# Transposing the forgetting-attention probabilities on the tensor engine instead of VectorE block transposes and DMA, with a new attention schedule

A Trainium2 kernel in raw Bass, reviewed for correctness before it was run.

## The reference

~~~python
import jax, jax.numpy as jnp
from jax import lax
import numpy as np
D_MODEL = 2048
BATCH = 1
SEQ = 256
DEPTH = 1
CHUNK = 64
HEAD_DIM = 64
N_HEADS_SWA = 16
N_KV_SWA = 4
N_HEADS_FOX = 16
WINDOW = 128
WINDOW_CHUNKS = WINDOW // CHUNK
Q_BLOCK = 128
ROPE_THETA = 10000.0
D_FF = 5632
CONV_W = 3
EPS = 1e-5
NEG_INF = -1e30
MIX_WIDTH = (N_HEADS_SWA + N_HEADS_FOX) * HEAD_DIM
SWA_Q = N_HEADS_SWA * HEAD_DIM
SWA_KV = N_KV_SWA * HEAD_DIM
FOX_W = N_HEADS_FOX * HEAD_DIM
IN_SPLITS = (SWA_Q, SWA_KV, SWA_KV, FOX_W, FOX_W, FOX_W, N_HEADS_FOX)
IN_WIDTH = SWA_Q + 2 * SWA_KV + 3 * FOX_W + N_HEADS_FOX
kernel_name = "hymba_swa_sink_fox_convffn"
def rms_norm(x, g):
    xf = x.astype(jnp.float32)
    y = xf * lax.rsqrt(jnp.mean(xf * xf, axis=-1, keepdims=True) + EPS)
    return (y * g.astype(jnp.float32)).astype(x.dtype)
def rope(x, pos):
    half = HEAD_DIM // 2
    inv_freq = 1.0 / (ROPE_THETA ** (jnp.arange(half, dtype=jnp.float32) * (2.0 / HEAD_DIM)))
    ang = pos.astype(jnp.float32)[:, None] * inv_freq[None, :]
    cos = jnp.cos(ang)[None, :, None, :]
    sin = jnp.sin(ang)[None, :, None, :]
    xf = x.astype(jnp.float32)
    x1, x2 = xf[..., :half], xf[..., half:]
    out = jnp.concatenate([x1 * cos - x2 * sin, x2 * cos + x1 * sin], axis=-1)
    return out.astype(x.dtype)
def swa_sink_attention(q, k, v, sinks):
    B, S = q.shape[0], q.shape[1]
    NC = S // CHUNK
    G = N_HEADS_SWA // N_KV_SWA
    qc = q.reshape(B, NC, CHUNK, N_KV_SWA, G, HEAD_DIM)
    kc = k.reshape(B, NC, CHUNK, N_KV_SWA, HEAD_DIM)
    vc = v.reshape(B, NC, CHUNK, N_KV_SWA, HEAD_DIM)
    def shift_chunks(a, j):
        return jnp.pad(a, ((0, 0), (j, 0), (0, 0), (0, 0), (0, 0)))[:, :NC]
    shifts = list(range(WINDOW_CHUNKS - 1, -1, -1))
    kb = jnp.concatenate([shift_chunks(kc, j) for j in shifts], axis=2)
    vb = jnp.concatenate([shift_chunks(vc, j) for j in shifts], axis=2)
    key_shift = jnp.asarray(np.repeat(np.array(shifts), CHUNK))
    valid = jnp.arange(NC)[:, None] >= key_shift[None, :]
    scale = 1.0 / float(np.sqrt(HEAD_DIM))
    s = jnp.einsum('bnqhgd,bnkhd->bnhgqk', qc, kb).astype(jnp.float32) * scale
    s = jnp.where(valid[None, :, None, None, None, :], s, NEG_INF)
    sink = sinks.astype(jnp.float32).reshape(N_KV_SWA, G)[None, None, :, :, None, None]
    m = jnp.maximum(jnp.max(s, axis=-1, keepdims=True), sink)
    p = jnp.exp(s - m)
    denom = jnp.sum(p, axis=-1, keepdims=True) + jnp.exp(sink - m)
    w = (p / denom).astype(v.dtype)
    o = jnp.einsum('bnhgqk,bnkhd->bnqhgd', w, vb)
    return o.reshape(B, S, N_HEADS_SWA * HEAD_DIM)
def forgetting_attention(q, k, v, log_f):
    B, S = q.shape[0], q.shape[1]
    NB = S // Q_BLOCK
    F = jnp.cumsum(log_f, axis=1).transpose(0, 2, 1)
    kt = k.transpose(0, 2, 1, 3)
    vt = v.transpose(0, 2, 1, 3)
    qb = q.reshape(B, NB, Q_BLOCK, N_HEADS_FOX, HEAD_DIM).transpose(1, 0, 3, 2, 4)
    Fq = F.reshape(B, N_HEADS_FOX, NB, Q_BLOCK).transpose(2, 0, 1, 3)
    key_pos = jnp.arange(S)
    scale = 1.0 / float(np.sqrt(HEAD_DIM))
    def block(args):
        qi, Fqi, i = args
        s = jnp.einsum('bhqd,bhkd->bhqk', qi, kt).astype(jnp.float32) * scale
        s = s + Fqi[..., None] - F[:, :, None, :]
        qpos = i * Q_BLOCK + jnp.arange(Q_BLOCK)
        mask = key_pos[None, :] <= qpos[:, None]
        s = jnp.where(mask[None, None], s, NEG_INF)
        p = jax.nn.softmax(s, axis=-1).astype(vt.dtype)
        return jnp.einsum('bhqk,bhkd->bhqd', p, vt)
    out = lax.map(block, (qb, Fq, jnp.arange(NB)))
    return out.transpose(1, 0, 3, 2, 4).reshape(B, S, N_HEADS_FOX * HEAD_DIM)
def conv_gated_ffn(h, w_up, conv_w, conv_b, w_down):
    S = h.shape[1]
    u = h @ w_up
    up = jnp.pad(u, ((0, 0), (CONV_W - 1, 0), (0, 0)))
    c = conv_b + sum(up[:, j:j + S] * conv_w[j] for j in range(CONV_W))
    gate, val = c[..., :D_FF], c[..., D_FF:]
    return (jax.nn.silu(gate) * val) @ w_down
def setup_inputs(seed: int = 0) -> dict:
    key = jax.random.key(seed)
    ks = jax.random.split(key, 14)
    f32 = jnp.float32
    x = jax.random.normal(ks[0], (BATCH, SEQ, D_MODEL), f32)
    norm_mix = 1.0 + 0.02 * jax.random.normal(ks[1], (DEPTH, D_MODEL), f32)
    w_in = jax.random.normal(ks[2], (DEPTH, D_MODEL, IN_WIDTH), f32) * D_MODEL ** -0.5
    sinks = 0.5 * jax.random.normal(ks[3], (DEPTH, N_HEADS_SWA), f32)
    b_f = jax.random.uniform(ks[4], (DEPTH, N_HEADS_FOX), f32, 1.0, 5.0)
    w_o = jax.random.normal(ks[5], (DEPTH, MIX_WIDTH, D_MODEL), f32) * MIX_WIDTH ** -0.5
    norm_ffn = 1.0 + 0.02 * jax.random.normal(ks[6], (DEPTH, D_MODEL), f32)
    w_up = jax.random.normal(ks[7], (DEPTH, D_MODEL, 2 * D_FF), f32) * D_MODEL ** -0.5
    conv_w = jax.random.normal(ks[8], (DEPTH, CONV_W, 2 * D_FF), f32) * CONV_W ** -0.5
    conv_b = 0.01 * jax.random.normal(ks[9], (DEPTH, 2 * D_FF), f32)
    w_down = jax.random.normal(ks[10], (DEPTH, D_FF, D_MODEL), f32) * D_FF ** -0.5
    norm_final = 1.0 + 0.02 * jax.random.normal(ks[11], (D_MODEL,), f32)
    return {"x": x, "norm_mix": norm_mix, "w_in": w_in, "sinks": sinks, "b_f": b_f,
            "w_o": w_o, "norm_ffn": norm_ffn, "w_up": w_up, "conv_w": conv_w,
            "conv_b": conv_b, "w_down": w_down, "norm_final": norm_final}
def reference(x, norm_mix, w_in, sinks, b_f, w_o, norm_ffn, w_up, conv_w, conv_b, w_down, norm_final):
    B, S = x.shape[0], x.shape[1]
    pos = jnp.arange(S)
    split_at = [int(v) for v in np.cumsum(IN_SPLITS)[:-1]]
    for l in range(DEPTH):
        h = rms_norm(x, norm_mix[l])
        proj = h @ w_in[l]
        qa, ka, va, qf, kf, vf, f_logit = jnp.split(proj, split_at, axis=-1)
        qa = rope(qa.reshape(B, S, N_HEADS_SWA, HEAD_DIM), pos)
        ka = rope(ka.reshape(B, S, N_KV_SWA, HEAD_DIM), pos)
        va = va.reshape(B, S, N_KV_SWA, HEAD_DIM)
        out_a = swa_sink_attention(qa, ka, va, sinks[l])
        qf = qf.reshape(B, S, N_HEADS_FOX, HEAD_DIM)
        kf = kf.reshape(B, S, N_HEADS_FOX, HEAD_DIM)
        vf = vf.reshape(B, S, N_HEADS_FOX, HEAD_DIM)
        log_f = jax.nn.log_sigmoid(f_logit.astype(jnp.float32) + b_f[l].astype(jnp.float32))
        out_b = forgetting_attention(qf, kf, vf, log_f)
        mixed = jnp.concatenate([out_a, out_b], axis=-1)
        x = x + mixed @ w_o[l]
        h = rms_norm(x, norm_ffn[l])
        x = x + conv_gated_ffn(h, w_up[l], conv_w[l], conv_b[l], w_down[l])
    return rms_norm(x, norm_final)
_drawn_inputs = setup_inputs
def setup_inputs(seed=0):
    import zlib
    import numpy as np
    out = dict(_drawn_inputs(seed))
    spreads = {}
    factors = {'norm_mix': 5.78, 'sinks': 8.0, 'norm_ffn': 3.85, 'conv_b': 8.0, 'norm_final': 2.909}
    for name, (base, spread) in spreads.items():
        noise = np.random.default_rng([zlib.crc32(name.encode()), seed]).standard_normal(out[name].shape)
        drawn = base * np.exp(spread * noise) if base else spread * noise
        out[name] = __import__('jax').numpy.asarray(drawn.astype(out[name].dtype))
    for name, factor in factors.items():
        out[name] = (out[name] * factor).astype(out[name].dtype)
    return out
~~~

## The kernel before

This version passed the check below.

Parts that the change does not touch are left out, as marked.

~~~python
import numpy as np
import concourse.bass as bass
from concourse import mybir
from contextlib import ExitStack
F32 = mybir.dt.float32
R32 = mybir.dt.float32r
ALU = mybir.AluOpType
ACT = mybir.ActivationFunctionType
AX = mybir.AxisListType
P = 128
D = 2048
S = 256
KB = D // P
MT = S // P
HD = 64
NKV = 4
NH = 16
F = 5632
FB = F // P
EPS = 1e-5
QSCALE = HD ** -0.5
COL_QA, COL_KA, COL_VA = 0, 1024, 1280
COL_QF, COL_KF, COL_VF, COL_F = 1536, 2560, 3584, 4608
RING = 4
WARM = 9
WARM_AGAIN = 6
LEAD = 3
TILE = 1024
VA_COLS = 256 + NH
SLOT = 4 * VA_COLS
QUADS = 4
UP_PAIRS = FB // 4
QUAD_STEPS = 8
UP_DVE_STEPS = 10
GROUPS = D // 512
DOWN_TILES = FB // 2
T_QUAD = 8
QUAD_TILES = 16
VALUE_TILES = tuple(range(12, 16))
T_WO = T_QUAD + QUADS * QUAD_TILES
PAIRS = KB // 2
T_UP = T_WO + GROUPS * PAIRS
UP_TILES = 8
T_DOWN = T_UP + UP_PAIRS * 2 * UP_TILES
OUT_CUTS = (0, 512, 1024, 1536, D)
LAST = RING
SUM_KT = tuple(range(4, 14))
PLAIN_KT = tuple(kt for kt in range(DOWN_TILES) if kt not in SUM_KT)
SUMS_AFTER = ((9, 10, 11, 13, 14, 15, 17, 18, 19, 20), (4, 5, 7, 8, 9, 10, 12, 13, 14, 15))
EXTRA = 2
COMBINE = {0: (0,), 1: (1, 2), 2: (3,), 3: (4,)}
# ... lines 52 to 61 left out
DOWN = down_plan()
DOWN_END = len(DOWN)
T_END = T_DOWN + DOWN_END
GROUP_END = [max(t for t, d in enumerate(DOWN) if d[0] == g) + 1 for g in range(2)]
SUMS_END = [max(t for t, d in enumerate(DOWN) if d[0] == g and d[1] == "sums") + 1 for g in range(2)]
# ... lines 67 to 75 left out
TSUMS = 2 * len(SUM_KT)
TSUM_TURNS = TSUMS // 2
TURN_DMAS = 10
assert TSUMS % 2 == 0
def turn_tile(turn, k):
    first, last = T_WO - 10, T_DOWN - 2
    return first + (turn * TURN_DMAS + k) * (last - first) // (TSUM_TURNS * TURN_DMAS)
WO_ORDER = [(0, 0), (0, 1), (0, 2), (0, 4), (0, 5), (0, 6), (1, 0), (1, 1), (1, 2), (1, 4),
            (0, 3), (0, 7), (1, 5), (1, 6), (1, 3), (1, 7)] + [(n, p) for n in (2, 3) for p in range(PAIRS)]
WO_LAST = [max(s for s, (g, _) in enumerate(WO_ORDER) if g == n) for n in range(GROUPS)]
WO_FIRST = [min(s for s, (g, _) in enumerate(WO_ORDER) if g == n) for n in range(GROUPS)]
BLOCK = 32
SIDE = P // BLOCK
TURN_TILES = (5, 5, 5, 4)
SQUARES_DONE = SIDE * SIDE
PARTS_A, PARTS_F = 16 * SIDE, 2 * 16 * SIDE
WO_TILES = len(WO_ORDER)
MOVES = {0: (0, 5), 1: (5, 9), 2: (9, 13), 3: (13, SIDE * SIDE)}
SUMS_AHEAD = 6
def step_of(j, v, per, c):
    return j * (2 * per) + (v * per + c)
def squares_of(n, s):
    after = s - WO_LAST[n]
    if not 0 <= after < TURN_TILES[n]:
        return ()
    return range(after * SQUARES_DONE // TURN_TILES[n], (after + 1) * SQUARES_DONE // TURN_TILES[n])
NEXT = QUAD_TILES
PE_SCORES = 13
SOFTMAX = 14
DVE_NORM_A = 15
ACT_EXP = {15: 0, NEXT: 1}
DVE_NORM = {NEXT: 0, NEXT + 1: 1}
TURN_A = NEXT
TURN = {NEXT + 1: 0, NEXT + 2: 1}
OUT_A = TURN_A + LEAD + RING
OUT = {s + LEAD + RING: p for s, p in TURN.items()}
PE_VALUES = NEXT + 7
EVACUATE = NEXT + 8
JOIN_VALUES = NEXT + 2
BIAS = 10
PARTED = (0, 2)
class Steps:
    def __init__(self, eng, sem):
        self.eng, self.sem, self.base, self.k, self.i, self.per = eng, sem, 0, 0, 0, 0
    def loop(self, i, first, per):
        self.base, self.k = self.base + self.k - first * per, 0
        self.i, self.per = i, per
    def end(self, passes_end):
        assert self.k == self.per, f"steps per pass: {self.k}"
        self.base, self.k, self.i, self.per = self.base + passes_end * self.per, 0, 0, 0
    def done(self, ins):
        ins.then_inc(self.sem, 1)
        self.k += 1
    def wait(self):
        self.eng.wait_ge(self.sem, self.i * self.per + (self.base + self.k))
class Sbuf:
    def __init__(self, nc):
# ... lines 133 to 139 left out
def program(nc, x, norm_mix, w_in, sinks, b_f, w_o, norm_ffn, w_up, conv_w, conv_b, w_down, norm_final,
            ident_c, tri_c, mask_b_c, cos_c, sin_c, out):
    ctx = ExitStack()
    with ctx:
        sbuf = Sbuf(nc)
        sb = sbuf.place
        def ps(name, shape):
            return ctx.enter_context(nc.psum_tensor(name, shape, F32))
        def sem(name):
            return ctx.enter_context(nc.semaphore(name))
# ... lines 150 to 254 left out
        vf_s, trig_s = sem("vf_s"), sem("trig_s")
        half_s, kq_s, evac_d, evac_a = sem("half_s"), sem("kq_s"), sem("evac_d"), sem("evac_a")
        ones_s = sem("ones_s")
        rms1_root, rms1_done, diag_done, rms1_ps, r1b_done = (sem(n) for n in (
            "rms1_root", "rms1_done", "diag_done", "rms1_ps", "r1b_done"))
        f_abs, f_ln, nlf_s, fcum_ps, fcum_s, nft_ps, nft_s, nft_out, bias_s = (sem(n) for n in (
            "f_abs", "f_ln", "nlf_s", "fcum_ps", "fcum_s", "nft_ps", "nft_s", "nft_out",
            "bias_s"))
        tri_s, kta_s, swap_s, krope_s, nsink_s, quad_s, fq_s = (sem(n) for n in (
            "tri_s", "kta_s", "swap_s", "krope_s", "nsink_s", "quad_s", "fq_s"))
        va_s, never_s, sa_s, sf_s, maxa_s, expa_s, read_s, negmax_s, exp_s, proba_s, prob_s = (sem(n) for n in (
            "va_s", "never_s", "sa_s", "sf_s", "maxa_s", "expa_s", "read_s", "negmax_s", "exp_s", "proba_s", "prob_s"))
        pt_s, d_pa, d_pf, pv_s, mixhi_s, mixlo_s = (sem(n) for n in ("pt_s", "d_pa", "d_pf", "pv_s", "mixhi_s", "mixlo_s"))
        y_s, yturn_s, yhi_s, ylo_s, ysq_s, y2_tot, y2_root, r2_s, r2_out, d_r2 = (sem(n) for n in (
            "y_s", "yturn_s", "yhi_s", "ylo_s", "ysq_s", "y2_tot", "y2_root", "r2_s", "r2_out", "d_r2"))
        pad_s, moved_s, moved_d, u_s, c0_s, conv_s, silu_s, gated_s, ghi_s, glo_s = (sem(n) for n in (
            "pad_s", "moved_s", "moved_d", "u_s", "c0_s", "conv_s", "silu_s", "gated_s", "ghi_s", "glo_s"))
        s_fp, shi_s, slo_s, first_s, comb_s = (sem(n) for n in (
            "s_fp", "shi_s", "slo_s", "first_s", "comb_s"))
        z_s, zsq_s, z_tot, z_root, z_rms, fin_a, fin_d, part_s, last_s = (sem(n) for n in (
            "z_s", "zsq_s", "z_tot", "z_root", "z_rms", "fin_a", "fin_d", "part_s", "last_s"))
        t13_dram = nc.dram_tensor("t13_dram", (TSUMS, P, TILE), F32).ap()
        t42_dram = nc.dram_tensor("t42_dram", (TSUMS, P, TILE), F32).ap()
        nft_dram = nc.dram_tensor("nft_dram", (NH, S), F32).ap()
        r2_dram = nc.dram_tensor("r2_dram", (MT, SIDE, BLOCK), F32).ap()
# ... lines 280 to 288 left out
            return raw[:, raw_slot(t)] if raw_slot(t) < RING else (raw_4, raw_5)[raw_slot(t) - RING]
        def act_both(k):
            return act_split[:, k].rearrange("p a n -> p (a n)")
        def side_by_side(slot):
            return split[:, slot].rearrange("p a n -> p (a n)")[:, 0:2 * TILE].rearrange("p (c a n) -> p c a n", c=4, a=2)
        def with_gates(t, slot):
            return t[:, slot].rearrange("p (c n) -> p c n", c=4)
        flat = prob[:]
        rows = flat[:, D:D + 5 * P].rearrange("p (j n) -> p j n", j=5)
        prob_a = flat[:, 0:1024].rearrange("p (i n) -> p i n", i=8)
        prob_f = flat[:, 1024:2560].rearrange("p (a b n) -> p a b n", a=2, b=2)
        turned_a = flat[:, 0:1024].rearrange("p (a h g x) -> p a h g x", a=SIDE, h=2, g=2)
        turned_f = flat[:, 1024:2560].rearrange("p (r a h t i) -> p r a h t i", r=2, a=SIDE, h=2, t=3)
        quarters = ((0, 8), (1024, 6), (1792, 6))
        y_turned = [flat[:, i * 1024:(i + 1) * 1024].rearrange("p (k n) -> p k n", k=4) for i in range(2)]
        vq = flat[:, 2688:2880].rearrange("p (k n) -> p k n", k=3)
        sc_a = sc_ps[:].rearrange("p h (i n) -> p (h i) n", i=4)
        eps = small[:, 0:1]
        ss1 = small[:, 2:4]
        root1 = small[:, 4:6]
        r1c = small[:, 6:8]
        ss3 = small[:, 8:16].rearrange("p (m g) -> p m g", m=2)
        part3 = small[:, 16:18]
        root3 = small[:, 18:20]
        r3 = small[:, 20:22]
        ss2 = small[:, 28:36].rearrange("p (m g) -> p m g", m=2)
# ... lines 315 to 320 left out
        def tap(j, b, n=1):
            return cst[:, bass.ds(32 + 88 * j + b, n)]
        block = ctx.enter_context(nc.Block())
        @block.sync
        def _(sp):
            def load_x(c):
                for m in range(MT):
                    sp.dma_start(nat[:, m, c * 512:(c + 1) * 512],
                                 x[0, m * P:(m + 1) * P, c * 512:(c + 1) * 512]).then_inc(d_x[c], 16)
            def load(t, slot, dst, src):
                sp.wait_ge(lo_done, t - (RING - 1))
                sp.dma_start(dst, src).then_inc(d_w[slot], 16)
            def blocks_out(part, q, landed):
                c0, n = quarters[part]
                sp.wait_ge(pt_s, q * 3 + (part + 1))
                for a in range(SIDE):
                    sp.dma_start(flat[:, c0 + a * n * BLOCK:c0 + (a + 1) * n * BLOCK],
                                 prob_t[a * BLOCK:(a + 1) * BLOCK, c0:c0 + n * P].rearrange("p (b x) -> p b x", b=SIDE)).then_inc(landed, 16)
            def attention(s, q):
                if s == OUT_A:
                    blocks_out(0, q, d_pa)
                if s in OUT:
                    blocks_out(1 + OUT[s], q, d_pf)
            def load_unit(j, n, col, attend):
                for kt in range(4):
                    load(j * QUAD_TILES + (T_QUAD + 4 * n + kt), kt, narrow(raw, kt), win[kt][:, :, bass.ds(col, 256)])
                    if attend:
                        attention(4 * n + kt + NEXT, j - 1)
            for kt in range(4):
                va_slot, ka_slot = 2 * kt % RING, (2 * kt + 1) % RING
                if kt == 0:
                    load_x(0)
                    sp.dma_start(rows[0:KB, 0], norm_mix.rearrange("a (b p) -> (a b) p", p=P)).then_inc(d_nrm, 16)
                if 2 * kt >= RING:
                    sp.wait_ge(lo_done, 2 * kt - (RING - 1))
                sp.dma_start(with_gates(raw, va_slot)[:, :, 0:256], win[kt][:, :, COL_VA:COL_VA + 256]).then_inc(d_w[va_slot], 16)
                sp.dma_start(with_gates(raw, va_slot)[:, :, 256:VA_COLS], win[kt][:, :, COL_F:COL_F + NH]).then_inc(d_w[va_slot], 16)
                if 2 * kt >= RING:
                    sp.wait_ge(lo_done, 2 * kt + 1 - (RING - 1))
                sp.dma_start(narrow(raw, ka_slot), win[kt][:, :, COL_KA:COL_KA + 256]).then_inc(d_w[ka_slot], 16)
                if kt < 3:
                    load_x(kt + 1)
            for dst, src in ((cos_t[:], cos_c), (sin_t[:], sin_c), (tri_f[:], tri_c), (mask_b[:], mask_b_c)):
                sp.dma_start(dst, src).then_inc(d_tab, 16)
            def quad(j, attend):
                for n, col in enumerate((COL_QA, COL_KF, COL_QF, COL_VF)):
                    load_unit(j, n, j * 256 + col, attend)
                    if n == 2:
                        sp.wait_ge(nft_out, 16)
                        sp.wait_ge(fcum_s, 1)
                        sp.wait_ge(trig_s, 2)
                        sp.dma_start(key_bias[:, bass.ds(j * 4, 4), P:384],
                                     nft_dram[bass.ds(j * 4, 4)].partition_broadcast(P)).then_inc(d_bias, 16)
# ... lines 374 to 384 left out
            for t, (g, kind, part, kt) in enumerate(DOWN):
                if t < RING:
                    sp.wait_ge(lo_done, T_DOWN + t - (RING - 1))
                elif raw_before(t):
                    sp.wait_ge(lo_done, T_DOWN + raw_before(t)[-1] + 1)
                else:
                    sp.wait_ge(glo_s, UP_PAIRS)
                dst = down_raw(t)[:, 0:TILE]
                if kind == "plain" or part == 0:
                    sp.dma_start(dst.rearrange("p (c n) -> p c n", c=2),
                                 wdn[kt][:, :, (2 * g + part) * 512:(2 * g + part + 1) * 512]).then_inc(d_w[raw_slot(t)], 16)
                elif part == 1:
                    sp.dma_start(dst[:, 512:TILE], wdn[kt][:, 1, (2 * g + 1) * 512:(2 * g + 2) * 512]).then_inc(d_w[raw_slot(t)], 16)
                else:
                    j = sums_index(t - part)
                    sp.wait_ge(tsum_s, j + 1)
                    sp.dma_start(dst, (t13_dram, t42_dram)[part - 2][j]).then_inc(d_w[raw_slot(t)], 16)
            for m in range(MT):
                for k in (1, 0, 2, 3):
                    if k == 0 and m == 1:
                        continue
                    if k == 0:
                        sp.wait_ge(fin_a, 1)
                    else:
                        sp.wait_ge(fin_d, 3 * m + k)
                    cols = slice(OUT_CUTS[k], OUT_CUTS[k + 1])
                    sp.dma_start(out[0, m * P:(m + 1) * P, cols], nat[:, m, cols]).then_inc(d_out, 16)
            sp.wait_ge(d_out, 128)
        @block.gpsimd
        def _(pool):
            pool.memset(ones[:], 1.0).then_inc(ones_s, 1)
            pool.wait_ge(d_x[1], 32)
            for j in range(3):
                pool.dma_start(rows[0:2 * FB, 1 + j], conv_w[0, j].rearrange("(b p) -> b p", p=P)).then_inc(d_cnv, 16)
            pool.dma_start(rows[0:2 * FB, 4], conv_b.rearrange("a (b p) -> (a b) p", p=P)).then_inc(d_cnv, 16)
            for dst, src in ((nsink[:, 0], sinks[0].partition_broadcast(P)), (nsink[:, 1], sinks[0].partition_broadcast(P)), (bf_b[:], b_f[0].partition_broadcast(P))):
                pool.dma_start(dst, src).then_inc(d_cst, 16)
            for c in range(4):
                pool.wait_ge(d_x[c], 32)
# ... lines 424 to 476 left out
            with pool.Fori(1, QUADS) as j:
                pool.wait_ge(mixlo_s, j * 2)
                copy_group_a(j)
                pool.tensor_copy(fq[:], fcum[:, :, bass.ds(j * 4, 4)]).then_inc(fq_s, 1)
# ... lines 481 to 485 left out
        def _(act):
            act.dma_start(ident[:], ident_c).then_inc(d_id, 16)
            act.dma_start(rows[KB:2 * KB, 0], norm_ffn.rearrange("a (b p) -> (a b) p", p=P)).then_inc(d_nrm, 16)
            st = Steps(act, act_step)
            def split_hi(t, slot, paired=False):
# ... lines 491 to 497 left out
            def split_hi_early(t):
                slot, n = t % RING, SLOT if t % 2 == 0 else TILE
                act.wait_ge(d_w[slot], (t // RING + 1) * (32 if t % 2 == 0 else 16))
                if t >= RING:
                    act.wait_ge(mm_done, t - (RING - 1))
                act.activation(hi[:, slot, 0:n], raw[:, slot, 0:n], ACT.Copy).then_inc(hi_done, 1)
            def split_hi_part(t, c):
                act.wait_ge(d_w[t], 32)
                ins = act.activation(with_gates(hi, t)[:, c], with_gates(raw, t)[:, c], ACT.Copy)
                ins.then_inc(hi_done if c == 3 else hi_part, 1)
            def input_hi(c):
                act.wait_ge(x_t, c // 2 + 1)
                act.activation(act_hi[:, c], x_banks[c][:, 0:S], ACT.Copy, scale=g1[:, c:c + 1]).then_inc(xhi, 1)
            def square(m):
                for c in range(4):
# ... lines 513 to 516 left out
            act.wait_ge(cst_t, 1)
            act.activation(cst[:, 0:2 * KB], pj[:, 3, 0:2 * KB], ACT.Copy).then_inc(cst_c, 1)
            act.wait_ge(cst_c, 1)
            for c in range(4):
# ... lines 521 to 540 left out
            def rope_swap(scale):
# ... lines 542 to 545 left out
                ins.then_inc(swap_s, 1)
            def cross_half(pair, dst):
                act.activation(dst[:], pj[:, 2 * pair:2 * pair + 2, S:2 * S], ACT.Copy).then_inc(half_s, 1)
            def values():
                act.activation(vf[:, 0], pj[:, 2, S:2 * S], ACT.Copy, scale=r1c[:, 0:1])
                act.activation(vf[:, 1], pj[:, 3, S:2 * S], ACT.Copy, scale=r1c[:, 1:2]).then_inc(evac_a, 1)
            act.wait_ge(pad_s, 1)
            st.wait()
# ... lines 554 to 568 left out
            act.wait_ge(rms1_ps, 1)
            act.activation(r1b[:], sc_ps[:, 0, 0:S], ACT.Copy).then_inc(r1b_done, 1)
            def attention(s, q):
                if s == SOFTMAX:
                    act.wait_ge(maxa_s, q + 1)
                    for i in range(8):
                        act.activation(prob_a[:, i], sc_a[:, i], ACT.Exp, bias=stat_a[:, 0, i:i + 1],
                                       accum_out=stat_a[:, 1, i:i + 1])
                    act.activation(stat_a[:, 3], stat_a[:, 2], ACT.Exp).then_inc(expa_s, 1)
                if s in ACT_EXP:
                    p = ACT_EXP[s]
                    act.wait_ge(negmax_s, q * 2 + (p + 1))
                    for t, (c0, c1) in enumerate(((0, 128), (128, 384))):
                        for h in range(2):
                            pr = prob_f[:, p, h, c0:c1]
                            ins = act.activation(pr, pr, ACT.Exp, bias=stat_f[:, p, 0, 2 * t + h:2 * t + h + 1],
                                                 accum_out=stat_f[:, p, 1, 2 * t + h:2 * t + h + 1])
                    ins.then_inc(exp_s, 1)
                if s == EVACUATE:
                    for n, chunk in enumerate((0, 8)):
                        act.wait_ge(pv_s, q * 2 + (n + 1))
                        act.activation(mix_hi[:, bass.ds(q * 2 + chunk, 2), :].rearrange("p a n -> p (a n)"), tr_ps[:, n],
                                       ACT.Copy).then_inc(mixhi_s, 1)
            def quad(j, attend):
                for s in range(QUAD_TILES):
                    if s in (8, 12):
                        act.wait_ge(mm_done, j * QUAD_TILES + (T_QUAD + s))
                        if attend:
                            act.wait_ge(sf_s, j * 2)
                        if s == 8:
                            cross_half(1, kf)
# ... lines 600 to 614 left out
                    elif s == 2:
                        act.wait_ge(krope_s, 1)
                        for h in range(2):
                            for e in range(2):
                                act.activation(kta[h * 64:h * 64 + 64, e::2, :], qa[e * 64:e * 64 + 64],
                                               ACT.Copy).then_inc(kta_s, 1)
                    elif s == 1:
                        act.wait_ge(nft_ps, 1)
                        act.activation(nft[:], sc_ps[0:NH, 1, 0:S], ACT.Copy).then_inc(nft_s, 1)
                        act.wait_ge(fcum_ps, 1)
                        act.activation(fcum[:].rearrange("p a n -> p (a n)"), tr_ps[:, 0, 0:MT * NH], ACT.Copy,
                                       scale=-1.0).then_inc(fcum_s, 1)
                        act.wait_ge(evac_a, 1)
                        act.activation(va[0:64, 1], va[64:128, 0], ACT.Copy).then_inc(va_s, 1)
                        act.activation(va[64:128, 1], va[0:64, 2], ACT.Copy).then_inc(va_s, 1)
                        act.wait_ge(cst_t, 2)
                        act.activation(cst[:, 2 * KB:384], tr_ps[:, 1, 128:480], ACT.Copy).then_inc(cst_c, 1)
                    elif s == 3:
                        act.activation(small[:, 24:25], eps, ACT.Exp)
# ... lines 634 to 647 left out
            def y_hi_turned(n):
                act.wait_ge(yturn_s, n + 1)
                for b in range(4):
                    k = 4 * n + b
                    act.activation(act_hi[:, k], y_turned[n % 2][:, b], ACT.Copy, scale=g2[:, k:k + 1]).then_inc(yhi_s, 1)
            for s, (n, pair) in enumerate(WO_ORDER):
                split_hi(T_WO + s + LEAD, (s + LEAD) % RING)
# ... lines 655 to 659 left out
            def root_of_squares(s):
# ... lines 661 to 663 left out
                if s == 2:
                    act.wait_ge(r2_s, 3)
                    for a in range(SIDE):
                        act.dma_start(r2_dram[:, a], r2_rows[a * BLOCK:a * BLOCK + MT]).then_inc(r2_out, 16)
                if s == 5:
                    act.wait_ge(r2_out, 16 * SIDE)
                    act.dma_start(r2b[:], r2_dram.rearrange("m a i -> (m a i)").partition_broadcast(P)).then_inc(d_r2, 16)
            def move_blocks(j, v, first, last, tiles_done):
# ... lines 672 to 690 left out
            def gated_hi(j):
                act.wait_ge(gated_s, j + 1)
                act.activation(g_hi[:, bass.ds(j * 4, 4), :].rearrange("p a n -> p (a n)"),
                               conv_o[:, 1].rearrange("p w n -> p (w n)"), ACT.Copy).then_inc(ghi_s, 1)
            def finish(j, v, s):
                if s in MOVES:
# ... lines 697 to 736 left out
            def sums_hi(q):
                act.wait_ge(s_fp, 4 * q + 4)
                act.activation(s_hi[:, q], sums[:, 0:384], ACT.Copy)
                act.activation(g_hi[:, 2 * SUM_KT[q], P:2 * P], sums[:, 384:512], ACT.Copy).then_inc(shi_s, 1)
            last_step = (UP_PAIRS - 1, 1)
            half = SIDE * SIDE // 2
            for t in range(DOWN_END):
# ... lines 744 to 759 left out
                for g in range(2):
                    if t == SUMS_END[g]:
                        act.wait_ge(mm_done, T_DOWN + SUMS_END[g])
                        if g == 0:
                            act.wait_ge(slo_s, len(SUM_KT))
                        act.activation(sums_of[g], p1, ACT.Copy).then_inc(first_s, 1)
                if t == SUMS_END[1]:
                    squares(0)
# ... lines 768 to 784 left out
        def _(dve):
# ... lines 786 to 836 left out
            for m in range(MT):
                dve.tensor_scalar(diag[:, m], ident[:], r1c[:, m:m + 1], None, ALU.mult).then_inc(diag_done, 1)
            dve.wait_ge(d_tab, 64)
            dve.tensor_copy(tri[:], tri_f[:]).then_inc(tri_s, 1)
            def join_halves(pair, dst, n):
                dve.wait_ge(half_s, n)
                dve.tensor_tensor(dst[:], dst[:], pj[:, 2 * pair:2 * pair + 2, 0:S], ALU.add).then_inc(evac_d, 1)
                dve.wait_ge(evac_d, n)
            def rope(dst, scale):
                st.done(dve.scalar_tensor_tensor(rope_a[:], rope_a[:], scale,
                                                 cos_r[:].unsqueeze(1).broadcast_to([P, 2, S]), ALU.mult, ALU.mult))
# ... lines 848 to 860 left out
            dve.wait_ge(f_ln, 1)
            st.wait()
            st.done(dve.tensor_tensor(fg[:, 5], fg[:, 3], fg[:, 4], ALU.subtract))
            st.wait()
            dve.tensor_copy(nlf_hi[:], fg[:, 5]).then_inc(nlf_s, 1)
            dve.wait_ge(nlf_s, 1)
            dve.tensor_tensor(nlf_lo[:], fg[:, 5], nlf_hi[:].bitcast(F32), ALU.subtract).then_inc(nlf_s, 1)
            join_halves(1, rope_a, 1)
            dve.wait_ge(r1b_done, 1)
            dve.tensor_tensor(cos_r[:], cos_t[:], r1b[:], ALU.mult).then_inc(trig_s, 1)
            dve.tensor_tensor(sin_r[:], sin_t[:], r1b[:], ALU.mult).then_inc(trig_s, 1)
            dve.wait_ge(trig_s, 2)
            def turn_quarters(part):
                c0, n = quarters[part]
                rows = flat[:, c0:c0 + n * P].rearrange("p (k i b) -> p b k i", k=n, b=SIDE)
                cols = prob_t[:, c0:c0 + n * P].rearrange("p (b k i) -> p b k i", k=n, b=SIDE)
                dve.transpose(cols, rows).then_inc(pt_s, 1)
            def attention(s, q):
                if s == SOFTMAX:
                    dve.wait_ge(quad_s, q + 1)
                    dve.wait_ge(sa_s, q + 1)
                    nsv = nsq[:].rearrange("p h g e -> p (h g e)")
                    st.done(dve.tensor_reduce(stat_a[:, 0], sc_a, AX.X, ALU.max, negate=True))
                    st.wait()
                    st.done(dve.tensor_tensor(stat_a[:, 0], stat_a[:, 0], nsv, ALU.min))
                    st.wait()
                    dve.tensor_tensor(stat_a[:, 2], stat_a[:, 0], nsv, ALU.subtract).then_inc(maxa_s, 1)
                for p in range(2) if s == SOFTMAX else ():
                    dve.wait_ge(fq_s, q + 1)
# ... lines 890 to 901 left out
                                                negate=True)
                    ins.then_inc(negmax_s, 1)
                if s == DVE_NORM_A:
                    dve.wait_ge(expa_s, q + 1)
                    st.done(dve.tensor_tensor(stat_a[:, 1], stat_a[:, 1], stat_a[:, 3], ALU.add))
                    st.wait()
                    st.done(dve.reciprocal(stat_a[:, 4], stat_a[:, 1]))
                    st.wait()
                    dve.tensor_tensor(prob_a, prob_a, stat_a[:, 4].unsqueeze(2).broadcast_to([P, 8, P]),
                                      ALU.mult).then_inc(proba_s, 1)
                if s == TURN_A:
                    dve.wait_ge(proba_s, q + 1)
                    turn_quarters(0)
                if s in DVE_NORM:
                    p = DVE_NORM[s]
                    dve.wait_ge(exp_s, q * 2 + (p + 1))
                    st.done(dve.reciprocal(stat_f[:, p, 2], stat_f[:, p, 1]))
                    st.wait()
                    for t, (c0, c1) in enumerate(((0, 128), (128, 384))):
                        pr = prob_f[:, p, :, c0:c1]
                        ins = dve.tensor_tensor(pr, pr, stat_f[:, p, 2, 2 * t:2 * t + 2].unsqueeze(2).broadcast_to([P, 2, c1 - c0]),
                                                ALU.mult)
                    ins.then_inc(prob_s, 1)
                if s in TURN:
                    p = TURN[s]
                    dve.wait_ge(prob_s, q * 2 + (p + 1))
                    turn_quarters(1 + p)
                if s == JOIN_VALUES:
                    dve.wait_ge(evac_a, q + 2)
                    for m in range(MT):
                        ins = dve.scalar_tensor_tensor(vf[:, m], pj[:, 2 + m, 0:S], r1c[:, m:m + 1], vf[:, m], ALU.mult, ALU.add)
                    ins.then_inc(vf_s, 1)
                if s == EVACUATE:
                    for n, chunk in enumerate((0, 8)):
                        dve.wait_ge(mixhi_s, q * 2 + (n + 1))
                        mh = mix_hi[:, bass.ds(q * 2 + chunk, 2), :].rearrange("p a n -> p (a n)").bitcast(F32)
                        dve.tensor_tensor(mix_lo[:, bass.ds(q * 2 + chunk, 2), :].rearrange("p a n -> p (a n)"), tr_ps[:, n], mh,
                                          ALU.subtract).then_inc(mixlo_s, 1)
            def quad(j, attend):
                for s in range(QUAD_TILES):
# ... lines 942 to 975 left out
            def make_y(n):
                for m in range(MT):
                    cols = nat[:, m, n * 512:(n + 1) * 512]
                    dve.tensor_tensor(cols, wo_banks[n % 2][m], cols, ALU.add).then_inc(y_s, 1)
            def turn_squares(n, squares):
                dve.wait_ge(y_s, 2 * n + 2)
# ... lines 982 to 1023 left out
            def scale_rows():
                st.wait()
                for pair in range(2):
                    rows = ub[:, 2 * pair:2 * pair + 2, 2:S + 2]
                    dve.tensor_tensor(rows, rows, r2b[:].unsqueeze(1).broadcast_to([P, 2, S]), ALU.mult).then_inc(u_s, 1)
            def conv_rest(j, v, pair):
                for w in range(2 * pair, 2 * pair + 2):
# ... lines 1031 to 1201 left out
            for m in range(MT):
# ... lines 1203 to 1210 left out
                for c0, c1 in zip(OUT_CUTS[1:3], OUT_CUTS[2:4]):
                    dve.tensor_scalar(nat[:, m, c0:c1], nat[:, m, c0:c1], r3[:, m:m + 1], None, ALU.mult).then_inc(fin_d, 1)
                dve.wait_ge(zsq_s, 4 + m)
                dve.tensor_scalar(nat[:, m, 3 * 512:D], z_gain[:, m], r3[:, m:m + 1], None, ALU.mult).then_inc(fin_d, 1)
        @block.tensor
        def _(pe):
# ... lines 1217 to 1230 left out
            for pr in range(2):
                turn_x_pair(pr)
                if pr == 0:
                    pe.wait_ge(d_nrm, 32)
                    pe.transpose(pj[:, 3, 0:2 * KB], rows[0:2 * KB, 0, :], ident[0:2 * KB, 0:2 * KB]).then_inc(cst_t, 1)
            warm(WARM_AGAIN)
            def mm3(dst, a_hi, a_lo, b_hi, b_lo, start=False):
                pe.matmul(dst, a_hi, b_hi, start=start, stop=False, skip_group_check=True)
                pe.matmul(dst, a_hi, b_lo, start=False, stop=False, skip_group_check=True)
# ... lines 1240 to 1290 left out
            pe.wait_ge(diag_done, 2)
            for m in range(MT):
                ins = pe.matmul(sc_ps[:, 0, m * P:(m + 1) * P], ones[:], diag[:, m], start=True, stop=True)
            ins.then_inc(rms1_ps, 1)
            def scores_ready(j, attend):
                pe.wait_ge(quad_s, j + 1)
                pe.wait_ge(krope_s, j + 2)
                pe.wait_ge(evac_d, j * 3 + 4)
                pe.wait_ge(kq_s, j * 2 + 2)
                if attend:
                    pe.wait_ge(expa_s, j)
                    pe.wait_ge(mixlo_s, j * 2)
                else:
                    pe.wait_ge(never_s, 1)
                    pe.wait_ge(cst_c, 2)
            def scores_a():
                for g, chunks, keys in ((0, (0, 3), (0, 128)), (1, (1, 2), (0, 64))):
                    for p in range(2):
                        for c in range(2):
                            for h in range(2):
                                half, c0 = slice(h * HD, (h + 1) * HD), g * 256 + p * P
                                n = 64 if chunks[c] == 0 else P
                                ins = pe.matmul(sc_ps[c * 64:c * 64 + 64, h, c0:c0 + n],
                                                qa[half, p, chunks[c] * 64:chunks[c] * 64 + 64],
                                                kq[half, keys[c]:keys[c] + n], start=g == 0 and p == 0, stop=True,
# ... lines 1316 to 1326 left out
            def values_a(q):
                pe.wait_ge(d_pa, q * PARTS_A + PARTS_A)
                banks = [tr_ps[h * HD:(h + 1) * HD, 0].rearrange("k (e c a i) -> k a c e i", e=2, c=4, a=2) for h in range(2)]
                for a in range(2):
                    for h in range(2):
                        pe.matmul(banks[h][:, a, 0:2], vq[:, 0], turned_a[:, a, h].rearrange("p g x -> p (g x)"),
                                  start=a == 0, stop=True, skip_group_check=True)
                for v, c, g in ((1, 2, 1), (2, 3, 0)):
                    for h in range(2):
                        ins = pe.matmul(banks[h][:, :, c], vq[:, v], turned_a[:, 2:4, h, g],
                                        start=False, stop=True, skip_group_check=True)
                ins.then_inc(pv_s, 1)
            def values_fox(q):
                pe.wait_ge(vf_s, q + 1)
                pe.wait_ge(d_pf, q * PARTS_F + PARTS_F)
                for p in range(2):
                    for k in range(2):
                        for h in range(2):
                            i = p * 2 + h
                            dst = tr_ps[h * HD:(h + 1) * HD, 1, p * S:(p + 1) * S].rearrange("k (t a i) -> k a t i", t=2, a=SIDE)
                            ins = pe.matmul(dst[:, :, k:2], vf[:, k, i * HD:(i + 1) * HD], turned_f[:, p, :, h, 2 * k:2 + k],
                                            start=p == 0 and k == 0, stop=k == 1, skip_group_check=True)
                ins.then_inc(pv_s, 1)
            def attention(s, q):
                if s == PE_VALUES:
                    values_a(q)
                    values_fox(q)
            def quad(j, attend):
                for s in range(QUAD_TILES):
                    n, kt = divmod(s, 4)
                    if kt == 0:
                        if n == 0:
                            if attend:
                                pe.wait_ge(evac_d, j * 3 + 1)
                                pe.wait_ge(read_s, j * 2)
                            else:
                                pe.wait_ge(evac_a, 1)
# ... lines 1364 to 1405 left out
            for s, (n, pair) in enumerate(WO_ORDER):
# ... lines 1407 to 1414 left out
                if (n, pair) == (0, QUADS - 1):
                    pe.wait_ge(mixlo_s, 2 * QUADS - 1)
                if (n, pair) == (0, 2 * QUADS - 1):
                    pe.wait_ge(mixlo_s, 2 * QUADS)
                pe.wait_ge(lo_done, T_WO + s + 1)
                wh, wl = wide(hi, s % RING), wide(lo, s % RING)
# ... lines 1421 to 1526 left out
NAMES = ("x", "norm_mix", "w_in", "sinks", "b_f", "w_o", "norm_ffn", "w_up", "conv_w", "conv_b", "w_down", "norm_final")
def kernel(**inputs):
# ... lines 1529 to 1533 left out
    args = [nc.dram_tensor(name, a.shape, mybir.dt.from_np(a.dtype), kind="ExternalInput").ap()
            for name, a in arrays.items()]
    result = nc.dram_tensor("result", (1, S, D), F32, kind="ExternalOutput").ap()
# ... lines 1537 to 1539 left out
~~~

## The change

The forgetting-attention probabilities used to reach key-major layout through VectorE 32x32 transposes into `prob_t` and then DMAs back into `flat`. This version transposes each head pair on the tensor engine into `tr_ps`. ScalarE then copies the result into `turned_f`, which now lives in `prob_t`. That removes eight DMAs per quad, takes two transposes off VectorE, and lets the value matmuls and their evacuation run two steps earlier. The sliding-window probabilities keep the VectorE and DMA route, with `ta_s` as their own semaphore.

~~~diff
--- before.py
+++ after.py
@@ -87,9 +87,9 @@
 BLOCK = 32
 SIDE = P // BLOCK
 TURN_TILES = (5, 5, 5, 4)
 SQUARES_DONE = SIDE * SIDE
-PARTS_A, PARTS_F = 16 * SIDE, 2 * 16 * SIDE
+PARTS_A = 16 * SIDE
 WO_TILES = len(WO_ORDER)
 MOVES = {0: (0, 5), 1: (5, 9), 2: (9, 13), 3: (13, SIDE * SIDE)}
 SUMS_AHEAD = 6
 def step_of(j, v, per, c):
@@ -105,13 +105,12 @@
 DVE_NORM_A = 15
 ACT_EXP = {15: 0, NEXT: 1}
 DVE_NORM = {NEXT: 0, NEXT + 1: 1}
 TURN_A = NEXT
-TURN = {NEXT + 1: 0, NEXT + 2: 1}
 OUT_A = TURN_A + LEAD + RING
-OUT = {s + LEAD + RING: p for s, p in TURN.items()}
-PE_VALUES = NEXT + 7
-EVACUATE = NEXT + 8
+TURN = {NEXT + 2: 0, NEXT + 3: 1}
+PE_VALUES = NEXT + 5
+EVACUATE = NEXT + 6
 JOIN_VALUES = NEXT + 2
 BIAS = 10
 PARTED = (0, 2)
 class Steps:
@@ -263,9 +262,9 @@
         tri_s, kta_s, swap_s, krope_s, nsink_s, quad_s, fq_s = (sem(n) for n in (
             "tri_s", "kta_s", "swap_s", "krope_s", "nsink_s", "quad_s", "fq_s"))
         va_s, never_s, sa_s, sf_s, maxa_s, expa_s, read_s, negmax_s, exp_s, proba_s, prob_s = (sem(n) for n in (
             "va_s", "never_s", "sa_s", "sf_s", "maxa_s", "expa_s", "read_s", "negmax_s", "exp_s", "proba_s", "prob_s"))
-        pt_s, d_pa, d_pf, pv_s, mixhi_s, mixlo_s = (sem(n) for n in ("pt_s", "d_pa", "d_pf", "pv_s", "mixhi_s", "mixlo_s"))
+        pt_ps, pt_s, ta_s, d_pa, pv_s, mixhi_s, mixlo_s = (sem(n) for n in ("pt_ps", "pt_s", "ta_s", "d_pa", "pv_s", "mixhi_s", "mixlo_s"))
         y_s, yturn_s, yhi_s, ylo_s, ysq_s, y2_tot, y2_root, r2_s, r2_out, d_r2 = (sem(n) for n in (
             "y_s", "yturn_s", "yhi_s", "ylo_s", "ysq_s", "y2_tot", "y2_root", "r2_s", "r2_out", "d_r2"))
         pad_s, moved_s, moved_d, u_s, c0_s, conv_s, silu_s, gated_s, ghi_s, glo_s = (sem(n) for n in (
             "pad_s", "moved_s", "moved_d", "u_s", "c0_s", "conv_s", "silu_s", "gated_s", "ghi_s", "glo_s"))
@@ -297,10 +296,9 @@
         rows = flat[:, D:D + 5 * P].rearrange("p (j n) -> p j n", j=5)
         prob_a = flat[:, 0:1024].rearrange("p (i n) -> p i n", i=8)
         prob_f = flat[:, 1024:2560].rearrange("p (a b n) -> p a b n", a=2, b=2)
         turned_a = flat[:, 0:1024].rearrange("p (a h g x) -> p a h g x", a=SIDE, h=2, g=2)
-        turned_f = flat[:, 1024:2560].rearrange("p (r a h t i) -> p r a h t i", r=2, a=SIDE, h=2, t=3)
-        quarters = ((0, 8), (1024, 6), (1792, 6))
+        turned_f = prob_t[:, 1024:2560].rearrange("p (a b n) -> p a b n", a=2, b=2)
         y_turned = [flat[:, i * 1024:(i + 1) * 1024].rearrange("p (k n) -> p k n", k=4) for i in range(2)]
         vq = flat[:, 2688:2880].rearrange("p (k n) -> p k n", k=3)
         sc_a = sc_ps[:].rearrange("p h (i n) -> p (h i) n", i=4)
         eps = small[:, 0:1]
@@ -329,19 +327,16 @@
                                  x[0, m * P:(m + 1) * P, c * 512:(c + 1) * 512]).then_inc(d_x[c], 16)
             def load(t, slot, dst, src):
                 sp.wait_ge(lo_done, t - (RING - 1))
                 sp.dma_start(dst, src).then_inc(d_w[slot], 16)
-            def blocks_out(part, q, landed):
-                c0, n = quarters[part]
-                sp.wait_ge(pt_s, q * 3 + (part + 1))
+            def blocks_out(q):
+                sp.wait_ge(ta_s, q + 1)
                 for a in range(SIDE):
-                    sp.dma_start(flat[:, c0 + a * n * BLOCK:c0 + (a + 1) * n * BLOCK],
-                                 prob_t[a * BLOCK:(a + 1) * BLOCK, c0:c0 + n * P].rearrange("p (b x) -> p b x", b=SIDE)).then_inc(landed, 16)
+                    sp.dma_start(flat[:, a * 256:(a + 1) * 256],
+                                 prob_t[a * BLOCK:(a + 1) * BLOCK, 0:1024].rearrange("p (b x) -> p b x", b=SIDE)).then_inc(d_pa, 16)
             def attention(s, q):
                 if s == OUT_A:
-                    blocks_out(0, q, d_pa)
-                if s in OUT:
-                    blocks_out(1 + OUT[s], q, d_pf)
+                    blocks_out(q)
             def load_unit(j, n, col, attend):
                 for kt in range(4):
                     load(j * QUAD_TILES + (T_QUAD + 4 * n + kt), kt, narrow(raw, kt), win[kt][:, :, bass.ds(col, 256)])
                     if attend:
@@ -583,8 +578,12 @@
                             pr = prob_f[:, p, h, c0:c1]
                             ins = act.activation(pr, pr, ACT.Exp, bias=stat_f[:, p, 0, 2 * t + h:2 * t + h + 1],
                                                  accum_out=stat_f[:, p, 1, 2 * t + h:2 * t + h + 1])
                     ins.then_inc(exp_s, 1)
+                if s in TURN:
+                    p = TURN[s]
+                    act.wait_ge(pt_ps, q * 2 + (p + 1))
+                    act.activation(turned_f[:, p], tr_ps[:, :, 0:384], ACT.Copy).then_inc(pt_s, 1)
                 if s == EVACUATE:
                     for n, chunk in enumerate((0, 8)):
                         act.wait_ge(pv_s, q * 2 + (n + 1))
                         act.activation(mix_hi[:, bass.ds(q * 2 + chunk, 2), :].rearrange("p a n -> p (a n)"), tr_ps[:, n],
@@ -869,13 +868,12 @@
             dve.wait_ge(r1b_done, 1)
             dve.tensor_tensor(cos_r[:], cos_t[:], r1b[:], ALU.mult).then_inc(trig_s, 1)
             dve.tensor_tensor(sin_r[:], sin_t[:], r1b[:], ALU.mult).then_inc(trig_s, 1)
             dve.wait_ge(trig_s, 2)
-            def turn_quarters(part):
-                c0, n = quarters[part]
-                rows = flat[:, c0:c0 + n * P].rearrange("p (k i b) -> p b k i", k=n, b=SIDE)
-                cols = prob_t[:, c0:c0 + n * P].rearrange("p (b k i) -> p b k i", k=n, b=SIDE)
-                dve.transpose(cols, rows).then_inc(pt_s, 1)
+            def turn_quarters():
+                rows = flat[:, 0:1024].rearrange("p (k i b) -> p b k i", k=8, b=SIDE)
+                cols = prob_t[:, 0:1024].rearrange("p (b k i) -> p b k i", k=8, b=SIDE)
+                dve.transpose(cols, rows).then_inc(ta_s, 1)
             def attention(s, q):
                 if s == SOFTMAX:
                     dve.wait_ge(quad_s, q + 1)
                     dve.wait_ge(sa_s, q + 1)
@@ -910,9 +908,9 @@
                     dve.tensor_tensor(prob_a, prob_a, stat_a[:, 4].unsqueeze(2).broadcast_to([P, 8, P]),
                                       ALU.mult).then_inc(proba_s, 1)
                 if s == TURN_A:
                     dve.wait_ge(proba_s, q + 1)
-                    turn_quarters(0)
+                    turn_quarters()
                 if s in DVE_NORM:
                     p = DVE_NORM[s]
                     dve.wait_ge(exp_s, q * 2 + (p + 1))
                     st.done(dve.reciprocal(stat_f[:, p, 2], stat_f[:, p, 1]))
@@ -921,12 +919,8 @@
                         pr = prob_f[:, p, :, c0:c1]
                         ins = dve.tensor_tensor(pr, pr, stat_f[:, p, 2, 2 * t:2 * t + 2].unsqueeze(2).broadcast_to([P, 2, c1 - c0]),
                                                 ALU.mult)
                     ins.then_inc(prob_s, 1)
-                if s in TURN:
-                    p = TURN[s]
-                    dve.wait_ge(prob_s, q * 2 + (p + 1))
-                    turn_quarters(1 + p)
                 if s == JOIN_VALUES:
                     dve.wait_ge(evac_a, q + 2)
                     for m in range(MT):
                         ins = dve.scalar_tensor_tensor(vf[:, m], pj[:, 2 + m, 0:S], r1c[:, m:m + 1], vf[:, m], ALU.mult, ALU.add)
@@ -1299,8 +1293,9 @@
                 pe.wait_ge(kq_s, j * 2 + 2)
                 if attend:
                     pe.wait_ge(expa_s, j)
                     pe.wait_ge(mixlo_s, j * 2)
+                    pe.wait_ge(pt_s, j * 2)
                 else:
                     pe.wait_ge(never_s, 1)
                     pe.wait_ge(cst_c, 2)
             def scores_a():
@@ -1337,18 +1332,27 @@
                                         start=False, stop=True, skip_group_check=True)
                 ins.then_inc(pv_s, 1)
             def values_fox(q):
                 pe.wait_ge(vf_s, q + 1)
-                pe.wait_ge(d_pf, q * PARTS_F + PARTS_F)
+                pe.wait_ge(pt_s, q * 2 + 2)
                 for p in range(2):
                     for k in range(2):
                         for h in range(2):
                             i = p * 2 + h
-                            dst = tr_ps[h * HD:(h + 1) * HD, 1, p * S:(p + 1) * S].rearrange("k (t a i) -> k a t i", t=2, a=SIDE)
-                            ins = pe.matmul(dst[:, :, k:2], vf[:, k, i * HD:(i + 1) * HD], turned_f[:, p, :, h, 2 * k:2 + k],
-                                            start=p == 0 and k == 0, stop=k == 1, skip_group_check=True)
+                            ins = pe.matmul(tr_ps[h * HD:(h + 1) * HD, 1, p * S + k * P:(p + 1) * S], vf[:, k, i * HD:(i + 1) * HD],
+                                            turned_f[:, p, h, k * S:S + k * P], start=p == 0 and k == 0, stop=k == 1,
+                                            skip_group_check=True)
                 ins.then_inc(pv_s, 1)
             def attention(s, q):
+                if s in TURN:
+                    p = TURN[s]
+                    pe.wait_ge(prob_s, q * 2 + (p + 1))
+                    if p == 1:
+                        pe.wait_ge(pt_s, q * 2 + 1)
+                    for h in range(2):
+                        for c in range(3):
+                            ins = pe.transpose(tr_ps[:, h, c * P:(c + 1) * P], prob_f[:, p, h, c * P:(c + 1) * P], ident[:])
+                    ins.then_inc(pt_ps, 1)
                 if s == PE_VALUES:
                     values_a(q)
                     values_fox(q)
             def quad(j, attend):
~~~

## The check

The check is the build for the chip, then a run in the instruction-level simulator with its race detector on. The run must end, and the outputs must be finite and agree with the reference within bounds. The ways it can end:

A. it passes
B. a data race: two accesses to the same memory (SBUF, PSUM or DRAM) that nothing orders, a PSUM bank conflict among them
C. a semaphore race: a wait that different increments can meet, or an increment or clear that is not ordered with a wait and can change what the wait sees
D. deadlock or hang: instructions wait on each other for ever, whether the build finds the cycle, the simulator stops, or the run times out
E. NaN or inf turns up in an output or on the way
F. wrong values: finite, but they differ from the reference by more than the check allows
G. a read of memory that was never written or still holds another tile's data, or an access out of bounds
H. the build refuses the kernel: no space, an operand or instruction that the hardware rules do not allow, or a check of the builder such as low-precision accumulation
I. the chip stops the program with an error

## The review, before the run

Some surrounding code is left out. Where the argument rests on the schedule, it uses the visible `LEAD`, `RING` and wait expressions.

**`tr_ps`, the newly shared buffer.** It now carries, in sequence, the transposes of pair 0, the transposes of pair 1, and the value products.
- Pair 0 transposes wait on `prob_s`. The earlier `read_s, j * 2` and `mixlo_s, j * 2` waits put them after older readers.
- Pair 1 over pair 0: PE runs `pe.wait_ge(pt_s, q * 2 + 1)` first. Safe.
- Values over pair 1: ScalarE reads both banks with `act.activation(turned_f[:, p], tr_ps[:, :, 0:384], ACT.Copy).then_inc(pt_s, 1)`. The matching wait `pe.wait_ge(pt_s, q * 2 + 2)` stands only in `values_fox`.

PE calls `values_a(q)` first. That function waits only on `d_pa`, then writes `tr_ps[h * HD:(h + 1) * HD, 0]`, which is bank 0 on all partitions. Half of the pair 1 copy is read from that bank.

**Does anything else order that pair?**
- `d_pa` comes from SP, which waits `ta_s` from VectorE step `NEXT`. Its load wait, at index 7, covers `lo_done` of tile 3. Neither depends on the ScalarE copy at `NEXT + 3`.
- Weight pipeline: ScalarE and VectorE split tile s + 3 at step s. PE at step 5 needs tile 5, which was split at ScalarE step 2. The pair 1 copy is at ScalarE step 3. The first tile that could prove it done is 6 or 7, needed at PE step 6 or 7.
- `vf_s` comes from VectorE at `NEXT + 2` and waits `evac_a`, which should come from a ScalarE step before the copy.
- The new `pt_s, j * 2` wait in `scores_ready` comes eight steps too late.

So the copy and the first `values_a` matmul are unordered. This first occurs in quad 1 with q = 0 and recurs every trip, including the tail in the output projection. DMA latency will usually hide it in time, but no semaphore closes it. The Trainium skill's "PSUM — Partial Sum Buffer" says a TensorE write meeting a ScalarE read in one bank and quadrant is a collision. The old version had no such reader, because ScalarE did not touch `tr_ps` before `EVACUATE`.

**`turned_f` in `prob_t`.** ScalarE writes columns 1024:2560, and the remaining DMA reads columns 0:1024, so they are disjoint. PE reads after `pt_s` reaches `q * 2 + 2`. The next quad's write waits `pt_ps`, which PE raises after its old reads. Safe.

**`prob_f`.** PE reads it after `prob_s`. VectorE refills it at `SOFTMAX` after `sa_s`, which PE raises after the transposes. Safe.

**Counts per quad.** `pt_ps` gains 2, `pt_s` 2, `ta_s` 1, `d_pa` 4 × 16 = 64 and `pv_s` 2. All waits match, and each of these semaphores has one kind of producer.

**Deadlock.** PE step 2 needs VectorE step 0. ScalarE step 2 needs PE step 2. PE step 3 needs ScalarE step 2 and VectorE step 1. `OUT_A` at load index 7 needs VectorE step 0. There is no cycle.

**Layout.** The three 128-column chunks become keys 0 × queries 0, keys 0 × queries 1, and keys 1 × queries 1. Slice `k * S:S + k * P` is 0:256 and then 256:384. Destinations have 256 and 128 columns. This agrees with `vf[:, k]`, and `mix_hi` still sees natural query order.

**Dtypes and start flags.** Parts of `flat` and all of `ident` are filled from fp32 DRAM over hardware queues, so an fp32 transpose is legal, as it already is for `rows`. `prob_t` is probably fp32 too. Bank 1 is started once per half, and later matmuls overwrite cleared columns or accumulate as intended.

**Least trusted place:** `values_a` writing bank 0 of `tr_ps` ahead of the `pt_s` wait in `values_fox`.

Chances: A 16%, B 72%, C 2%, D 3%, E 1%, F 3%, G 1%, H 2%, I 0%.

Forecast: B.

## The result

The version failed with a data race.

~~~text
PsumBankConflict: PSUM bank conflict (core 0): PE WRITE(tr_ps) and the earlier Activation READ(tr_ps) both use PSUM bank 6, partitions 0-31, and nothing orders them: the earlier instruction is Activation instruction #107 and engine PE is only synchronized with Activation instructions through #105. Two engines may not access one 2048-byte PSUM bank within the same 32-partition quadrant at the same time, reads included and whether or not their bytes overlap (here partitions 0-127 on Activation and 0-63 on PE): the bank is one single-ported RAM per partition and the hardware does not arbitrate. On trn2 the NEFF runs to completion and NRT reports TRAINIUM_NC_ERROR_TYPE_PSUM_COLLISION (NRT_EXEC_COMPLETED_WITH_ERR, code 1004), a colliding read can return corrupted data and a colliding Activation or DVE write is mostly dropped; measured for every pairing of a PE write, an Activation read or write and a DVE read or write in one block, clean across quadrants and across banks. Order the two with a semaphore wait, or put them on different banks. (neuron-cc's scheduler fences such pairs, in a pass concourse does not run; Tile serializes the accesses to each PSUM bank.)
Prior Instruction I-1529 : ACT Activation wait:S[pt_ps]>=R[Activation_tmp_1494] out=[dt.float32@prob_t_70_set+1792:[[2560, 128], [1, 768]]] in=[dt.float32@tr_ps_set:[[1024, 128], [512, 2], [1, 384]], 0, 1, 0] func=ActivationFunctionType.Copy  update:S[pt_s]++1
Current Instruction I-4920 :  PE Matmult wait:S[d_pa]>=R[PE_tmp_4917] out=[dt.float32@tr_ps_set:[[1024, 64], [64, 2], [256, 2], [1, 32]]] in=[dt.float32@prob_69_set:[[3072, 128], [1, 128]], dt.float32@prob_69_set+2688:[[3072, 128], [1, 64]]] start_tensor_calc=True stop_tensor_calc=True tile_size=(128, 64) tile_position=(0, 0) 
~~~

## The repair

A later version passed the same check. Against the failing version:

~~~diff
--- before.py
+++ after.py
@@ -1315,31 +1315,31 @@
                     for c in range(2):
                         for h in range(2):
                             half = slice(h * HD, (h + 1) * HD)
                             ins = pe.matmul(fox_banks[p][h][c * 64:c * 64 + 64, c0:c0 + n],
                                             qf[half, p, q0 + c * 64:q0 + c * 64 + 64], kf[half, p, 0:n], start=c0 == 0,
                                             stop=True, skip_group_check=True)
                 ins.then_inc(sf_s, 1)
             def values_a(q):
                 pe.wait_ge(d_pa, q * PARTS_A + PARTS_A)
+                pe.wait_ge(pt_s, q * 2 + 2)
                 banks = [tr_ps[h * HD:(h + 1) * HD, 0].rearrange("k (e c a i) -> k a c e i", e=2, c=4, a=2) for h in range(2)]
                 for a in range(2):
                     for h in range(2):
                         pe.matmul(banks[h][:, a, 0:2], vq[:, 0], turned_a[:, a, h].rearrange("p g x -> p (g x)"),
                                   start=a == 0, stop=True, skip_group_check=True)
                 for v, c, g in ((1, 2, 1), (2, 3, 0)):
                     for h in range(2):
                         ins = pe.matmul(banks[h][:, :, c], vq[:, v], turned_a[:, 2:4, h, g],
                                         start=False, stop=True, skip_group_check=True)
                 ins.then_inc(pv_s, 1)
             def values_fox(q):
                 pe.wait_ge(vf_s, q + 1)
-                pe.wait_ge(pt_s, q * 2 + 2)
                 for p in range(2):
                     for k in range(2):
                         for h in range(2):
                             i = p * 2 + h
                             ins = pe.matmul(tr_ps[h * HD:(h + 1) * HD, 1, p * S + k * P:(p + 1) * S], vf[:, k, i * HD:(i + 1) * HD],
                                             turned_f[:, p, h, k * S:S + k * P], start=p == 0 and k == 0, stop=k == 1,
                                             skip_group_check=True)
                 ins.then_inc(pv_s, 1)
             def attention(s, q):
~~~

## Which parts matter

Each of these was run through the same check:

- only the part of the repair at lines 1324 to 1324 (from `banks = [tr_ps[h * HD:(h + 1) * HD, 0].rearrange("k (e c a i) -> k a c`) of the failing version: passed the check
- only the part of the repair at lines 1336 to 1336 (from `pe.wait_ge(pt_s, q * 2 + 2)`) of the failing version: failed with a data race, as before

## Why

**The fault.** PE writes bank 0 of `tr_ps` in `values_a(q)` while ScalarE may still be copying the pair 1 transposes out of that bank.

The change gave `tr_ps` a new reader. In the attention step of pair p, ScalarE runs `act.activation(turned_f[:, p], tr_ps[:, :, 0:384], ACT.Copy).then_inc(pt_s, 1)`. This reads 384 columns from each of the two banks on all 128 partitions. After the pair 1 transposes, PE's next write to `tr_ps` is the value step:

- `if s == PE_VALUES:` calls `values_a(q)` and then `values_fox(q)`.
- `values_a` waits only on `pe.wait_ge(d_pa, q * PARTS_A + PARTS_A)` and then writes `tr_ps[h * HD:(h + 1) * HD, 0]`.
- The wait that covers the pair 1 copy, `pe.wait_ge(pt_s, q * 2 + 2)`, stands in `values_fox`, after those writes.

The semaphore `d_pa` does not bring in the copy. SP raises it with the DMAs of `blocks_out`, which wait on `ta_s`. VectorE raises `ta_s` in `turn_quarters` at `TURN_A = NEXT`. The pair 1 copy is at `NEXT + 3`. For pair 0, PE has `pe.wait_ge(pt_s, q * 2 + 1)` before the pair 1 transposes, so only the pair 1 copy is left open.

**Reading the message.** The output `prob_t_70_set+1792` with 768 columns is `turned_f[:, 1]`, since 1024 + 2 × 384 = 1792. So the earlier instruction is the pair 1 copy.

The PE instruction waits on `d_pa` and writes `tr_ps` at offset 0 on 64 partitions. Its steps are 64, 256 and 1, which are c, e and i of the `(e c a i)` view, with a = 0. Its SBUF operands start at offset 0 (`turned_a`) and 2688 (`vq`). That is the first matmul of `values_a`, with a = 0 and h = 0.

PE is synchronized with ScalarE through #105 and the copy is #107, so nothing orders the pair. The checker goes by bank and quadrant, so overlapping bytes are not required.

**The repair.** The added line `pe.wait_ge(pt_s, q * 2 + 2)` in `values_a` removes the fault. `pt_s` rises twice per quad, so q * 2 + 2 is first reached when the pair 1 copy of quad q completes. The increment sits on the copy itself, so this is a real order between the read and the write, and a cure. With only that part, the check passed.

The deletion of the same wait from `values_fox` has nothing to do with the cure. Alone, it failed with the data race as before. With the added line in place, the later wait is redundant: `values_a(q)` runs first on the same engine with the same q, and it has already waited for that value.

**Not settled.** The message does not say in which trip the conflict was reported, nor which instruction #105 is. No run shows whether the two accesses would overlap in time, or whether any value came out wrong.

## On a chip

Yes, if the two accesses meet in time: the Trainium skill's "PSUM — Partial Sum Buffer" says a TensorE write and a ScalarE read in the same bank and quadrant raise `PSUM_COLLISION` (status 1004), and that colliding reads mostly return wrong data, which here would be the probabilities in `turned_f`. The tool message also gives code 1004, and says that a colliding read can return corrupted data. Nothing shown measures whether the DMA behind `d_pa` would land late enough to keep them apart.

## The review in hindsight

The review named both the cause and the letter. The deciding step was to read the two value functions in call order: `values_a(q)` comes first, "waits only on `d_pa`", and writes bank 0, while the `pt_s` wait stands in `values_fox`. It then followed `d_pa` back through SP and `ta_s` to VectorE, and asked whether any other wait could stand in for the missing one.

Two statements go beyond the code. "ScalarE did not touch `tr_ps` before `EVACUATE`" is too broad: the `s == 1` branch of ScalarE's `quad` reads `tr_ps[:, 0, 0:MT * NH]` and `tr_ps[:, 1, 128:480]`. Those one-time reads belong to the setup, and PE has `pe.wait_ge(cst_c, 2)` after the second. They do not alter the conclusion.

"DMA latency will usually hide it in time" rests on nothing that was timed.

## What to carry to other kernels

When a change gives a PSUM buffer a new reader on another engine, find the first later write to each of its banks and check that a wait on that reader's completion stands before it. A wait placed in the function that consumes the copied data can be too late for another function that overwrites the bank first. Judge the conflict by bank and 32-partition quadrant, because disjoint bytes do not make it safe.
